# A change to a kernel

A Trainium2 kernel in Tile. Each change is traced through the code before it is run; then its result is given, and at the end why.

## The inputs

From the reference program:

~~~python
D_MODEL = 1024
BATCH = 1
SEQ = 512
DEPTH = 1
PLE_DIM = 256
MIX_WIDTH = D_MODEL
ATTN_WIDTH = MIX_WIDTH // 2
CONV_WIDTH = MIX_WIDTH - ATTN_WIDTH
V_DIM = 64
NOPE_DIM = 64
ROPE_DIM = 32
N_ATTN_HEADS = ATTN_WIDTH // V_DIM
Q_RANK = D_MODEL // 4
KV_RANK = D_MODEL // 4
N_CONV_GROUPS = 8
CONV_K = 3
IN_COLS = Q_RANK + KV_RANK + ROPE_DIM + 3 * CONV_WIDTH
D_FF = ((8 * D_MODEL // 3 + 255) // 256) * 256
ROPE_THETA = 10000.0
Q_BLOCK = 128
EPS = 1e-6
DEPTH_2 = 2
CHUNK = 64
N_MIXERS = 2
RET_HEADS = 4
RET_DK = D_MODEL // RET_HEADS
RET_DV = 2 * RET_DK
RET_QK = RET_HEADS * RET_DK
RET_VW = RET_HEADS * RET_DV
ROPE_BASE = 10000.0
ATT_HEADS = 16
ATT_DH = D_MODEL // ATT_HEADS
PAST_CHUNKS = 8
BAND_PAST = PAST_CHUNKS * CHUNK
BAND = (PAST_CHUNKS + 1) * CHUNK
MAX_REL = 256
REL_TABLE = MAX_REL + CHUNK
D_FF_2 = 4 * D_MODEL
_drawn_inputs = setup_inputs
def setup_inputs(seed=0):
    out = dict(first_inputs(seed))
    for name, value in second_inputs(seed + 1).items():
        if name != "x":
            out[name + "_2"] = value
    return out
def setup_inputs(seed=0):
    import zlib
    import numpy as np
    out = dict(_drawn_inputs(seed))
    spreads = {}
    factors = {'ple_norm': 3.065,
     'mix_norm_g_2': 4.024,
     'ret_gn_g_2': 8.0,
     'att_rel_bias_2': 8.0,
     'mlp_norm_g_2': 3.259}
    for name, (base, spread) in spreads.items():
        noise = np.random.default_rng([zlib.crc32(name.encode()), seed]).standard_normal(out[name].shape)
        drawn = base * np.exp(spread * noise) if base else spread * noise
        out[name] = __import__('jax').numpy.asarray(drawn.astype(out[name].dtype))
    for name, factor in factors.items():
        out[name] = (out[name] * factor).astype(out[name].dtype)
    return out
~~~

## The kernel

This version passes the check below. Parts that the changes do not touch are left out, as marked.

~~~python
from contextlib import ExitStack
import concourse.bass as bass
import concourse.tile as tile
from concourse import mybir
from concourse._compat import with_exitstack
F32 = mybir.dt.float32
F32R = mybir.dt.float32r
I32 = mybir.dt.int32
AF = mybir.ActivationFunctionType
ALU = mybir.AluOpType
AX = mybir.AxisListType
P = 128
T = 512
NT = T // P
D = 1024
KT = D // P
EPS = 1e-6
HW = 80
N_E = (19, 11)
W_OUT = (8, 2, 2, 13, 13)
DOWN = (12, 1, 3, 10, 12)
HC = 100
HE = 60
HT = 30
PER = (14, 10, 6)
OUT = (6, 6)
LAT = (6, 6, 12, 6, 5, 8, 2)
HID = (0, 9)
N_RET = (8, 5)
N_MLP = ((9, 8), (9, 5))
N_CH = (14, 12)
GG = (6, 7, 6)
FIN = (5, 8)
CO = (4, 11)
PER2 = (10,) * 8 + (13, 10, 9) + (10,) * 5 + (3,)
BIG = 1.0e30
MAGIC = 12582912.0
INV2PI = (0.15911865234375, 3.628432750701904e-05, 6.4192136051133275e-09, 1.4246381851990009e-12)
GAINS = [
    ("mix_pre", 8), ("q_norm", 2), ("kv_norm", 2), ("conv_w", 12), ("attn_gn", 4), ("conv_gn", 4),
    ("mix_post", 8), ("ffn_pre", 8), ("ffn_post", 8), ("ple", 8), ("mix0", 8), ("mix1", 8),
    ("ret_gn", 16), ("mlp0", 8), ("mlp1", 8), ("final", 8),
]
GOFF = {}
_n = 0
for _name, _cnt in GAINS:
    GOFF[_name] = _n
    _n += _cnt
NGAIN = _n
@with_exitstack
def kernel_body(
    ctx: ExitStack,
    tc: tile.TileContext,
    xT, pT, pos, gains, ident_c, trig_c, causal_c, rope_c, decay_c, strips,
    w_lat, w_in, w_uqk, w_uv, w_oa, w_oc, w_gu, w_gate, w_up, w_down, w_ple_proj, w_pg, w_ple_gate,
    r_qkg, r_v, r_out, a_qk, a_v, a_out, m_w1, m_w2,
    outT,
):
    nc = tc.nc
    act, dve, pe, sp = nc.scalar, nc.vector, nc.tensor, nc.sync
    const = ctx.enter_context(tc.tile_pool(name="const", bufs=1))
    wpool = ctx.enter_context(tc.tile_pool(name="wpool", bufs=3))
    ppool = ctx.enter_context(tc.tile_pool(name="ppool", bufs=22))
    tpool = ctx.enter_context(tc.tile_pool(name="tpool", bufs=8))
    spool = ctx.enter_context(tc.tile_pool(name="spool", bufs=2))
    dpool = ctx.enter_context(tc.tile_pool(name="dpool", bufs=1, space=bass.MemoryType.DRAM))
    psum = ctx.enter_context(tc.tile_pool(name="psum", bufs=8, space=bass.MemoryType.PSUM))
    ctx.enter_context(tc.manual_schedule(engines={mybir.EngineType.PE}))
    def pair():
        return ppool.tile([P, 2, T], F32R, tag="p", name="pair")
    def tmp(dt=F32):
        return tpool.tile([P, T], dt, tag="t", name="tmp")
    def bank(n=T):
        return psum.tile([P, n], F32, tag="b", name="bank")
    def small(n=NT, dt=F32, tag="sm"):
        return spool.tile([P, n], dt, tag=tag, name="small", bufs=12 if tag == "sm" else 4)
    def f32(ap):
        return ap.bitcast(F32)
    def g_(name, i):
        c = GOFF[name] + i
        return gn[:, c:c + 1]
    def mul(out, a, b):
        dve.tensor_tensor(out=out, in0=a, in1=b, op=ALU.mult)
    def add(out, a, b):
        dve.tensor_tensor(out=out, in0=a, in1=b, op=ALU.add)
    def sub(out, a, b):
        dve.tensor_tensor(out=out, in0=a, in1=b, op=ALU.subtract)
    def copy(out, a):
        act.activation(out, a, AF.Copy)
    def split(dst, src, rows=slice(0, P)):
        copy(dst[rows, 0, :], src[rows, :])
        sub(dst[rows, 1, :], src[rows, :], f32(dst[rows, 0, :]))
    def split_gain(src, gain, dst=None, tok=slice(0, T)):
        dst = pair() if dst is None else dst
        act.activation(dst[:, 0, tok], src[:, tok], AF.Copy, scale=gain)
        dve.scalar_tensor_tensor(out=dst[:, 1, tok], in0=src[:, tok], scalar=gain, in1=f32(dst[:, 0, tok]),
                                 op0=ALU.mult, op1=ALU.subtract)
        return dst
    def apply_norm(dst, src, gain, r):
        dve.scalar_tensor_tensor(out=dst, in0=src, scalar=gain, in1=r, op0=ALU.mult, op1=ALU.mult)
    def weight_tiles(pool=None):
        raw = wpool.tile([P, 8 * P], F32, tag="wr", name="wr")
        return [raw] + [(pool or wpool).tile([P, 8 * P], F32R, tag=t, name=t) for t in ("wh", "wl")]
    def load_weights(t, src, c):
        raw, hi, lo = t
        sp.dma_start(raw[:, c], src[:, c])
        with tc.high_priority(offset=HW):
            copy(hi[:, c], raw[:, c])
            sub(lo[:, c], raw[:, c], f32(hi[:, c]))
    def weights(src, n=8 * P):
        t = weight_tiles()
        load_weights(t, src, slice(0, n))
        return t[1:]
    def rows(src, mt, k0=0, nk=8):
        return src[mt * P:(mt + 1) * P, k0 * P:(k0 + nk) * P]
    def mm3(out, ah, al, bh, bl, start, stop):
        pe.matmul(out, lhsT=ah, rhs=bh, start=start, stop=False)
        pe.matmul(out, lhsT=al, rhs=bh, start=False, stop=False)
        pe.matmul(out, lhsT=ah, rhs=bl, start=False, stop=stop)
    ALL = slice(0, T)
    HALVES = (slice(0, T // 2), slice(T // 2, T))
    def units(out, w, cols, acts, start=True, stop=True, tok=ALL):
        hi, lo = w
        n = len(acts)
        for i, (c, a) in enumerate(zip(cols, acts)):
            mm3(out[:, tok], hi[:, c:c + P], lo[:, c:c + P], a[:, 0, tok], a[:, 1, tok],
                start and i == 0, stop and i == n - 1)
            if i < n - 1:
                yield
    def load4(src, n, acts=None, prepare=None, start=0, pool=None):
        out = []
        for kk in range(start, start + n):
            w = weight_tiles(pool)
            for k in range(2):
                load_weights(w, src[kk * P:(kk + 1) * P, :], slice(k * T, (k + 1) * T))
                if prepare is not None:
                    acts.append(prepare(2 * kk + k))
            out.append(w[1:])
        return out
    def units4(outs, src, acts, prepare=None, loaded=None, tok=ALL, pool=None):
        loaded = [] if loaded is None else loaded
        for kk in range(KT // 2):
            if kk == len(loaded):
                loaded += load4(src, 1, acts, prepare, kk, pool if kk < 3 else None)
            w = loaded[kk]
            for k in range(2):
                a = acts[2 * kk + k]
                for m in range(4):
                    c = slice(k * T + m * P, k * T + (m + 1) * P)
                    mm3(outs[m][:, tok], w[0][:, c], w[1][:, c], a[:, 0, tok], a[:, 1, tok],
                        kk + k == 0, kk == KT // 2 - 1 and k == 1)
                    yield
    def units_tok(outs, src, r0, acts):
        nk = len(acts)
        for kk in range(nk // 2):
            w = weights(src[(r0 + kk) * P:(r0 + kk + 1) * P, :])
            for t in range(NT):
                ts = slice(t * P, (t + 1) * P)
                for k in range(2):
                    a = acts[2 * kk + k]
                    c = slice(k * T, (k + 1) * T)
                    mm3(outs[t], a[:, 0, ts], a[:, 1, ts], w[0][:, c], w[1][:, c],
                        kk + k == 0, 2 * kk + k == nk - 1)
                    if 2 * kk + k < nk - 1 or t < NT - 1:
                        yield
    def pull(gen, n):
        for _ in range(n):
            next(gen, None)
    def drain(gen):
        for _ in gen:
            pass
    K8 = [k * P for k in range(KT)]
    class Norm:
        def __init__(self, n, t0=0, nt=NT, acc=None):
            self.n, self.nt = n, nt
            self.tok = slice(t0 * P, (t0 + nt) * P)
            self.acc, self.r, self.col = acc, None, None
            self.waiting = []
        def square(self, src):
            w = self.nt * P
            if self.acc is None:
                self.acc = tmp()[:, :w]
                act.activation(self.acc, src, AF.Square)
            else:
                t = tmp()[:, :w]
                act.activation(t, src, AF.Square)
                add(self.acc, self.acc, t)
        def column(self):
            ps = bank()
            for t in range(self.nt):
                ts = slice(t * P, (t + 1) * P)
                pe.transpose(ps[:, ts], self.acc[:, ts], ident)
            with tc.high_priority(offset=HC):
                self.root(ps)
        def root(self, ps):
            a, na, u, h, y, w = (small(dt=d, tag=g)[:, :self.nt] for d, g in ((F32, "sm"),) * 4 + ((I32, "smi"), (F32, "sm")))
            dve.tensor_reduce(out=a, in_=ps.rearrange("p (t f) -> p t f", f=P)[:, :self.nt, :], op=ALU.add, axis=AX.X)
            dve.tensor_scalar(a, a, 1.0 / self.n, EPS, ALU.mult, ALU.add)
            dve.tensor_scalar(y, a.bitcast(I32), -0.5, 1595932665.0, ALU.mult, ALU.add)
            dve.tensor_scalar(na, a, -0.703952253, None, ALU.mult)
            y = y.bitcast(F32)
            mul(u, y, y)
            mul(u, u, na)
            dve.scalar_tensor_tensor(out=y, in0=u, scalar=0.703952253 * 2.38924456, in1=y, op0=ALU.add, op1=ALU.mult)
            mul(u, y, y)
            mul(h, u, a)
            dve.tensor_scalar(w, y, 0.375, None, ALU.mult)
            dve.scalar_tensor_tensor(out=h, in0=h, scalar=-10.0 / 3.0, in1=h, op0=ALU.add, op1=ALU.mult)
            dve.scalar_tensor_tensor(out=w, in0=h, scalar=5.0, in1=w, op0=ALU.add, op1=ALU.mult)
            self.col = w
        def spread(self, sbuf=True):
            ps = bank()[:, :self.nt * P]
            for t in range(self.nt):
                pe.transpose(ps[:, t * P:(t + 1) * P], self.col[:, t:t + 1].to_broadcast([P, P]), ident)
            self.r = ps
            if sbuf:
                self.r = spool.tile([P, T], F32, tag="rb", name="rb", bufs=3)
                with tc.high_priority(offset=HC):
                    copy(self.r, ps)
            for f in self.waiting:
                f()
        def then(self, f):
            if self.r is None:
                self.waiting.append(f)
            else:
                f()
        def run(self, gen, a=10, b=8):
            pull(gen, a)
            self.column()
            pull(gen, b)
            self.spread()
    class SplitNorm:
        def __init__(self, n):
            self.whole = Norm(n)
        def square(self, src):
            self.whole.square(src)
        def fold(self):
            acc = self.whole.acc
            self.halves = [Norm(self.whole.n, t, 2, acc[:, t * P:(t + 2) * P]) for t in (0, 2)]
    class Head:
        def __init__(self, qp, kp, rws, strip, scale, vps, c, done, on_act=False, stacked=0):
            self.on_act, self.stacked = on_act, stacked
            self.qp, self.kp, self.rws, self.strip, self.scale = qp, kp, rws, strip, scale
            self.vps, self.c, self.done = vps, c, done
            self.mx, self.sm, self.rs = small(), small(), small()
            self.s = {}
            self.pt = None
        def scores(self, i):
            n = (i + 1) * P
            qs = slice(i * P, n)
            ps = bank()
            qp, kp, rws, col = self.qp, self.kp, self.rws, slice(i, i + 1)
            if self.stacked:
                e = self.stacked - 1
                pe.matmul(ps[:, :n], lhsT=qp[:, e, qs], rhs=kp[0][:, e, :n], start=True, stop=False)
                pe.matmul(ps[:, :n], lhsT=qp[:, e, qs], rhs=kp[1][:, e, :n], start=False, stop=True)
            else:
                mm3(ps[:, :n], qp[rws, 0, qs], qp[rws, 1, qs], kp[rws, 0, :n], kp[rws, 1, :n], True, True)
            s = self.s[i] = tmp()
            dve.tensor_tensor_reduce(out=s[:, :n], in0=ps[:, :n], in1=self.strip[:, T - n:T], scale=-self.scale,
                                     scalar=3.0e38, op0=ALU.add, op1=ALU.min, accum_out=self.mx[:, col])
            act.activation(s[:, :n], s[:, :n], AF.Exp, bias=self.mx[:, col], scale=-1.0,
                           accum_out=self.sm[:, col])
            dve.reciprocal(self.rs[:, col], self.sm[:, col])
            if self.on_act:
                act.activation(s[:, :n], s[:, :n], AF.Copy, scale=self.rs[:, col])
            else:
                dve.tensor_scalar(s[:, :n], s[:, :n], self.rs[:, col], None, ALU.mult)
        def turn(self, i, ptp):
            if self.pt is None:
                self.pt = [ptp.tile([P, 13 * P], F32R, tag=f"pt{e}", name="pt") for e in range(2)]
            pt, s = bank(), self.s.pop(i)
            for j in range(i + 1):
                pe.transpose(pt[:, j * P:(j + 1) * P], s[:, j * P:(j + 1) * P], ident)
            ptv = pt.rearrange("p (j n) -> p j n", j=NT)[:, :i + 1, :]
            o = P if i == 3 else 0
            dh, dl = (t[:, o:o + 12 * P].rearrange("p (j n) -> p j n", j=NT)[:, :i + 1, i * P - o:i * P - o + P]
                      for t in self.pt)
            with tc.high_priority(offset=HT):
                copy(dh, ptv)
                sub(dl, ptv, f32(dh))
        def pv(self):
            po = bank()
            for j in range(NT):
                v = self.vps[j][:, self.c:self.c + P]
                ks = slice(4 * j * P, (3 * j + NT) * P)
                both = (po[:, j * P:], v, self.pt[0][:, ks])
                one = (po[:64, j * P:], v[:, :64], self.pt[1][:, ks])
                for o, a, b in (both, one) if j < NT - 1 else (one, both):
                    pe.matmul(o, lhsT=a, rhs=b, start=j == 0 and a is v, stop=j == NT - 1 and a is v)
            self.done(po)
    def join(dst, po):
        t = tmp()
        copy(t[:64, :], po[64:, :])
        add(dst, po[:64, :], t[:64, :])
    def value_tile(pool, ps, col=None):
        if pool is None:
            v = pair().rearrange("p e t -> p (e t)")
        else:
            v = pool.tile([P, 2 * T], F32R, tag="v", name="v", bufs=4)
        v4 = v.rearrange("p (h e d) -> p h e d", e=2, d=64)
        s3 = ps.rearrange("p (h d) -> p h d", d=64)
        if col is None:
            copy(v4[:, :, 0, :], s3)
            sub(v4[:, :, 1, :], s3, f32(v4[:, :, 0, :]))
        else:
            act.activation(v4[:, :, 0, :], s3, AF.Copy, scale=col)
            dve.scalar_tensor_tensor(out=v4[:, :, 1, :], in0=s3, scalar=col, in1=f32(v4[:, :, 0, :]),
                                     op0=ALU.mult, op1=ALU.subtract)
        return v
    def attention(n, head, fill, per, ptp, last, ahead=lambda h: None):
        prev = None
        for h in range(n + 1):
            cur = head(h) if h < n else None
            if cur:
                cur.scores(3)
                pull(fill, 2)
                cur.scores(2)
            else:
                pull(fill, last)
            if prev:
                prev.pv()
            if cur:
                pull(fill, 1)
                cur.scores(1)
                cur.scores(0)
                if h + 1 < n:
                    ahead(h + 1)
                pull(fill, per(h) - 5)
                cur.turn(3, ptp)
                pull(fill, 1)
                cur.turn(2, ptp)
                pull(fill, 1)
                cur.turn(1, ptp)
                cur.turn(0, ptp)
            prev = cur
    gn = const.tile([P, NGAIN], F32, name="gn", tag="gn")
    xs = []
    for kt in range(KT):
        t = const.tile([P, T], F32, name=f"x{kt}", tag=f"x{kt}")
        xs.append(t)
    warm = small(1)
    dve.memset(warm, 0.0)
    copy(warm, warm)
    ident = const.tile([P, P], F32, name="ident", tag="ident")
    pp, es, n_e, es_t = [], [], Norm(D), []
    def embed_load():
        for k in range(2):
            pr = pair()
            raw = tmp()
            act.dma_start(raw, pT[k * P:(k + 1) * P, :])
            split(pr, raw)
            pp.append(pr)
    def embed(n):
        for mt in range(len(es), len(es) + n):
            if mt % 2 == 0:
                w = weights(w_ple_proj[(mt // 4) * P:(mt // 4 + 1) * P, mt % 4 * 2 * P:(mt % 4 + 2) * 2 * P], 4 * P)
            ps = bank()
            yield from units(ps, w, K8[:2] if mt % 2 == 0 else K8[2:4], pp)
            y = f32(es_t[mt // 2][:, mt % 2, :])
            with tc.high_priority(offset=HE):
                copy(y, ps)
            es.append(y)
            if mt >= 6:
                n_e.square(y)
            yield
    ys, ys_t, mixed = [], [], []
    n_post = SplitNorm(D)
    with tc.tile_pool(name="m1", bufs=1) as m1, tc.tile_pool(name="pt1", bufs=1) as ptp:
        tcst = m1.tile([P, 1], F32, name="tcst", tag="tcst")
        posi = m1.tile([P, 64], I32, name="posi", tag="posi")
        causal = m1.tile([P, T], F32, name="causal", tag="causal")
        n_x = Norm(D)
        hn = []
        nc.gpsimd.dma_start(gn, gains)
        act.dma_start(xs[0], xT[:P, :])
        def first_in(kt):
            if kt > 0:
                sp.dma_start(xs[kt], xT[kt * P:(kt + 1) * P, :])
            if kt == 3:
                sp.dma_start(tcst, trig_c)
                sp.dma_start(posi, pos)
                sp.dma_start(ident, ident_c)
            if kt == KT - 1:
                sp.dma_start(causal, causal_c)
            return split_gain(xs[kt], g_("mix_pre", kt))
        lat_ps = [bank() for _ in range(4)]
        drain(units4(lat_ps, w_lat, hn, first_in))
        for kt in range(KT):
            n_x.square(xs[kt])
        trig = m1.tile([P, T], F32, name="trig", tag="trig")
        def angles():
            posf, ang, k_, fr, acc, al = (m1.tile([P, 64], F32, name=f"a{i}", tag=f"a{i}") for i in range(6))
            ah = m1.tile([P, 64], F32R, name="ah", tag="ah")
            sc = m1.tile([P, 3, 64], F32, name="sc", tag="sc")
            dve.tensor_copy(posf, posi)
            dve.tensor_scalar(ang, posf, tcst[:, 0:1], None, ALU.mult)
            dve.tensor_copy(ah, ang)
            sub(al, ang, f32(ah))
            first = True
            for a, ns in ((f32(ah), 4), (al, 3)):
                for c in INV2PI[:ns]:
                    dve.tensor_scalar(k_, a, c, MAGIC, ALU.mult, ALU.add)
                    dve.tensor_scalar(k_, k_, MAGIC, None, ALU.subtract)
                    t = acc if first else fr
                    dve.scalar_tensor_tensor(out=t, in0=a, scalar=c, in1=k_, op0=ALU.mult, op1=ALU.subtract)
                    if not first:
                        add(acc, acc, fr)
                    first = False
            for i, off in enumerate((0.25, 0.5, 0.0)):
                dve.tensor_scalar(fr, acc, off, None, ALU.add)
                dve.tensor_scalar(k_, fr, MAGIC, None, ALU.add)
                dve.tensor_scalar(k_, k_, MAGIC, None, ALU.subtract)
                sub(sc[:, i, :], fr, k_)
            act.activation(sc, sc, AF.Sin, scale=6.2831850)
            hbm = dpool.tile([8, 16, 3, 64], F32, name="hbm", tag="hbm")
            nc.gpsimd.dma_start(hbm.rearrange("b f i n -> (b f) i n"), sc)
            for q, i in enumerate((0, 0, 1, 2) * 2):
                r0 = 16 * q
                nc.gpsimd.dma_start(trig[r0:r0 + 16, :].rearrange("f (b n) -> f b n", b=8),
                                    hbm[:, :, i, :].rearrange("b f n -> f b n"))
        angles()
# ... lines 423 to 425 left out
        def rotated_keys(i):
            for e, rw in enumerate((slice(64, 128), slice(0, 64))):
                split(keys[i][e], krs[0], rw)
        def first_fill():
            w = weights(rows(w_in, 0))
            ps = bank()
            yield from units(ps, w, K8, hn)
            def key_rope(ps=ps):
                z, z2 = tmp(), tmp()
                kr = m1.tile([P, T], F32, name="kr", tag="kr")
                mul(z, ps, n_x.r)
                mul(z, z, trig)
                copy(z2[0:32, :], z[32:64, :])
                add(kr[0:32, :], z[0:32, :], z2[0:32, :])
                for r0 in (32, 64, 96):
                    copy(kr[r0:r0 + 32, :], kr[0:32, :])
                krs.append(kr)
                rotated_keys(0)
            late.append(key_rope)
            yield
            for c in range(4):
                zz = []
                for part in (1, 2, 0):
                    w = weights(rows(w_in, 1 + 4 * part + c))
                    ps = bank()
                    yield from units(ps, w, K8, hn)
                    def gate(ps=ps, part=part, c=c, zz=zz):
                        if part == 1:
                            zz.append(tmp())
                            copy(zz[0], ps)
                        elif part == 2:
                            u = zz[0]
                            mul(u, ps, u)
                            mul(u, u, r_sq)
                            y = m1.tile([P, T], F32, name=f"conv{c}", tag=f"conv{c}")
                            conv.append(y)
                            dve.tensor_scalar(y, u, g_("conv_w", c), None, ALU.mult)
                            for k in (1, 2):
                                dve.scalar_tensor_tensor(out=y[:, k:], in0=u[:, :T - k],
                                                         scalar=g_("conv_w", 4 * k + c), in1=y[:, k:],
                                                         op0=ALU.mult, op1=ALU.add)
                        else:
                            y = conv[c]
                            mul(y, ps, y)
                            mul(y, y, n_x.r)
                            n_conv.square(y)
                    if vps:
                        gate()
                    else:
                        late.append(gate)
                    yield
# ... lines 477 to 480 left out
        def latents():
            for m in range(4):
                z = tmp()
                mul(z, lat_ps[m], n_x.r)
                n_lat[m // 2].square(z)
                zs.append(z)
        n_x.then(latents)
        n_x.run(fill, *LAT[:2])
        pull(fill, LAT[2])
        n_lat[0].column()
        n_lat[1].column()
        pull(fill, LAT[3])
        for i in (1, 0):
            n_lat[i].spread()
# ... lines 495 to 502 left out
        r_sq = m1.tile([P, T], F32, name="r_sq", tag="r_sq")
# ... lines 504 to 506 left out
        att = [m1.tile([P, T], F32, name=f"att{i}", tag=f"att{i}") for i in range(4)]
# ... lines 508 to 532 left out
        def conv_out():
            for mt in range(KT):
                if mt % 2 == 0:
                    w = weights(rows(w_oc, mt // 2))
                    ys_t.append(pair())
                ps = bank()
                yield from units(ps, w, K8[mt % 2 * 4:mt % 2 * 4 + 4], mixed)
                ys.append(f32(ys_t[-1][:, mt % 2, :]))
                n_conv.then(lambda y=ys[-1], ps=ps: mul(y, ps, n_conv.r))
                yield
# ... lines 543 to 566 left out
        def mla_head(h):
            def done(po):
                join(att[h // 2][64 * (h % 2):64 * (h % 2) + 64, :], po)
                if h % 2:
                    n_att.square(att[h // 2])
            return Head(qs.pop(h), keys[h // 2 % 2][h % 2], slice(0, P), causal, 96 ** -0.5, vps, h * P, done, True)
# ... lines 573 to 593 left out
        def out_unit(mt, ps, w, tok):
            yield from units(ps, w, K8[mt % 2 * 4:mt % 2 * 4 + 4], heads, tok=tok)
            def evacuate():
                y, t = ys[mt][:, tok], tmp()[:, tok]
                mul(t, ps[:, tok], n_att.r[:, tok])
                add(y, y, t)
                (n_post if tok == ALL else n_post.halves[HALVES.index(tok)]).square(y)
            n_att.then(evacuate)
            yield
        def att_out():
            for mt in range(5):
                if mt % 2 == 0:
                    w = weights(rows(w_oa, mt // 2))
                yield from out_unit(mt, bank(), w, ALL)
            ws = [w] + [weights(rows(w_oa, 3))] * 2
            ps3 = [bank() for _ in ws]
            n_post.fold()
            for tok in HALVES:
                for k in range(3):
                    yield from out_unit(5 + k, ps3[k], ws[k], tok)
# ... lines 614 to 619 left out
    ff = tc.tile_pool(name="ff", bufs=3, reuse_waits="tile")
    ffp = ff.__enter__()
    def post_norm_add(norm, ys, gname, nxt):
        tok = norm.tok
        for mt in range(KT):
            t = tmp()
            apply_norm(t[:, tok], ys[mt][:, tok], g_(gname, mt), norm.r)
            add(xs[mt][:, tok], xs[mt][:, tok], t[:, tok])
            nxt(mt, tok)
    def boundary(norm, ys, gname, nxt, fill, counts, src, acts, loaded):
        a, b = norm.halves
        pull(fill, counts[1])
# ... lines 632 to 643 left out
        return banks, units4(banks, src, acts, loaded=loaded, tok=b.tok)
    es_t += [pair(), pair()]
    hn = [pair() for _ in range(KT)]
    def ffn_in(mt, tok):
        split_gain(xs[mt], g_("ffn_pre", mt), hn[mt], tok)
# ... lines 649 to 651 left out
    for mt in range(KT):
# ... lines 653 to 658 left out
    def hidden(hid, pg, pu):
        tg, tu = tmp(), tmp()
        mul(tg, pg, n_x.r)
        act.activation(tg, tg, AF.Silu)
        mul(tu, pu, n_x.r)
        mul(tu, tu, tg)
        pr = pair()
        split(pr, tu)
        hid.append(pr)
    def hidden_group(hid, tiles):
        for i in tiles:
            ps = []
            for src in (w_gate, w_up):
                w = weights(rows(src, i))
                ps.append(bank())
                yield from units(ps[-1], w, K8, hn)
                if src is w_up:
                    n_x.then(lambda ps=ps: hidden(hid, *ps))
                yield
    h0 = 0
    for nh in (8, 8, 6):
# ... lines 680 to 689 left out
        for mt in range(KT - 3 if last else KT):
# ... lines 691 to 693 left out
            if h0 == 0:
                y = ffp.tile([P, T], F32, name=f"f{mt}", tag=f"f{mt}", bufs=1)
# ... lines 696 to 705 left out
            def down_last(norm):
                tok = norm.tok
                for mt in range(KT - 3, KT):
                    w, ps = ws[mt - KT + 3], ps3[mt - KT + 3]
                    yield from units(ps, w, K8[:nh], hid, tok=tok)
                    add(accs[mt][:, tok], accs[mt][:, tok], ps[:, tok])
                    norm.square(accs[mt][:, tok])
                    yield
# ... lines 714 to 721 left out
    def ple_in(mt, tok):
        copy(hx[mt][:, 0, tok], xs[mt][:, tok])
        sub(hx[mt][:, 1, tok], xs[mt][:, tok], f32(hx[mt][:, 0, tok]))
    w4 = load4(w_pg, 1, pool=ffp)
    banks, rest = boundary(n_post, accs, "ffn_post", ple_in, embed(2), DOWN, w_pg, hx, w4)
    def embed_add(ps, mt):
        t = tmp()
        act.activation(t, ps, AF.Sigmoid)
        mul(t, t, es[mt])
        add(xs[mt], xs[mt], t)
    class Next:
        def __init__(self, gname):
            self.gname, self.norm, self.hn = gname, Norm(D), [None] * KT
        def take(self, mt):
            self.hn[mt] = split_gain(xs[mt], g_(self.gname, mt))
            self.norm.square(xs[mt])
    nx = Next("mix0")
    n_e.run(rest, *N_E)
    for mt in range(KT):
        apply_norm(es[mt], es[mt], g_("ple", mt), n_e.r)
    drain(rest)
    for mt in range(KT):
# ... lines 744 to 752 left out
    def mlp(i, now, nxt):
        norm, hn = now.norm, now.hn
        def square_relu(hid, ps):
            t = tmp()
            mul(t, ps, norm.r)
            dve.scalar_tensor_tensor(out=t, in0=t, scalar=0.0, in1=t, op0=ALU.max, op1=ALU.mult)
            pr = pair()
            split(pr, t)
            hid.append(pr)
        def group(hid, grp):
            for j in range(8):
                w = weights(rows(m_w1, i * 32 + grp * 8 + j))
                ps = bank()
                yield from units(ps, w, K8, hn)
                norm.then(lambda ps=ps: square_relu(hid, ps))
                yield
        for grp in range(4):
            hid = []
            gen = group(hid, grp)
            if grp == 0:
                norm.run(gen, *N_MLP[i])
            drain(gen)
            ends = grp == 3 and nxt is None
            for mt in range(KT - 3 if ends else KT):
                w = weights(rows(m_w2, i * KT + mt, grp * 8))
                ps = bank()
                drain(units(ps, w, K8, hid))
                add(xs[mt], xs[mt], ps)
                if ends:
                    final.square(xs[mt])
                elif grp == 3:
                    nxt.take(mt)
            if ends:
                finish(hid, [weights(rows(m_w2, i * KT + mt, grp * 8)) for mt in range(KT - 3, KT)])
    final = SplitNorm(D)
    def finish(hid, ws):
        ps3 = [bank() for _ in ws]
        def product(norm):
            tok = norm.tok
            for w, ps, x in zip(ws, ps3, xs[KT - 3:]):
                yield from units(ps, w, K8, hid, tok=tok)
                add(x[:, tok], x[:, tok], ps[:, tok])
                norm.square(x[:, tok])
                yield
        def output(norm, out):
            tok = norm.tok
            norm.spread(False)
            if norm is b:
                rows_, r = norm.r, tmp()[:, tok]
                norm.spread(False)
                copy(r, norm.r)
            for mt in range(KT):
                o = out[mt // 2][:, mt % 2, tok]
                if norm is a:
                    apply_norm(o, xs[mt][:, tok], g_("final", mt), norm.r)
                elif mt in (5, 7):
                    nc.gpsimd.tensor_tensor(out=o, in0=o, in1=r, op=ALU.mult)
                else:
                    mul(o, o, rows_)
                if mt % 2:
                    dst = outT[(mt - 1) * P:(mt + 1) * P, tok].rearrange("(e p) t -> p e t", e=2)
                    (sp, act)[mt // 2 % 2].dma_start(dst, out[mt // 2][:, :, tok])
# ... lines 815 to 825 left out
        for mt in range(KT):
            act.activation(out[mt // 2][:, mt % 2, b.tok], xs[mt][:, b.tok], AF.Copy, scale=g_("final", mt))
        output(b, out)
    with tc.tile_pool(name="m2", bufs=1, reuse_waits="tile") as m2:
        cs = []
        for i in range(2):
            t = m2.tile([P, T], F32, name=f"rc{i}", tag=f"rc{i}")
# ... lines 833 to 837 left out
        def query_key(h):
            decs[h] = m2.tile([P, T], F32, name="dec", tag="dec", bufs=2)
# ... lines 840 to 843 left out
                def turn(ps=ps):
                    t1, t2, t3 = tmp(), tmp(), tmp()
                    mul(t1, ps[0], cs[0])
                    mul(t2, ps[1], cs[1])
                    sub(t1, t1, t2)
                    mul(t2, ps[0], cs[1])
                    mul(t3, ps[1], cs[0])
                    add(t2, t2, t3)
                    for t in (t1, t2):
                        pr = pair()
                        split(pr, t)
                        qks[h].append(pr)
# ... lines 856 to 862 left out
        def values(h):
# ... lines 864 to 866 left out
            for t in range(NT):
# ... lines 868 to 870 left out
                pr = m2.tile([P, 2, T], F32R, tag="rv", name="rv", bufs=8)
                act.activation(pr[:, 0, :], v, AF.Identity, bias=s)
                dve.scalar_tensor_tensor(out=pr[:, 1, :], in0=v, scalar=s, in1=f32(pr[:, 0, :]),
                                         op0=ALU.add, op1=ALU.subtract)
                vps.append(pr)
            return vps
        def retain(h):
            qk = qks.pop(h)
            pts = []
            for j in range(NT):
                n = T - j * P
                ps = bank()
                ms = slice(j * P, (j + 1) * P)
                for k in range(2):
                    qp, kp = qk[k], qk[2 + k]
                    mm3(ps[:, :n], kp[:, 0, ms], kp[:, 1, ms], qp[:, 0, j * P:], qp[:, 1, j * P:],
                        k == 0, k == 1)
                t = tmp()
                mul(t[:, :n], ps[:, :n], decs[h][:, :n])
                pr = m2.tile([P, 2, T], F32R, tag="rv", name="rv", bufs=8)
                copy(pr[:, 0, :n], t[:, :n])
                sub(pr[:, 1, :n], t[:, :n], f32(pr[:, 0, :n]))
                pts.append(pr)
            return pts
        def outputs(vps, pts, gnorm):
            os_ = []
            for e in range(4):
                po = bank()
                es_ = slice(e * P, (e + 1) * P)
                for j in range(NT):
                    n = T - j * P
# ... lines 902 to 905 left out
                o = f32(ot[:, e % 2, :])
                copy(o, po)
                gnorm.square(po)
                os_.append(o)
            return os_
        def gates(h, gnorm, os_, ys):
            for e in range(4):
                w = weights(rows(r_qkg, 16 + 4 * h + e))
                ps = bank()
                yield from units(ps, w, K8, hn)
                t = tmp()
                mul(t, ps, norm.r)
                act.activation(t, t, AF.Silu)
                def finish(t=t, e=e):
                    mul(t, t, gnorm.r)
                    dve.scalar_tensor_tensor(out=t, in0=os_[e], scalar=g_("ret_gn", 4 * h + e), in1=t,
                                             op0=ALU.mult, op1=ALU.mult)
                    pr = pair()
                    split(pr, t)
                    ys.append(pr)
# ... lines 926 to 929 left out
        norm.run(gen, *N_RET)
        drain(gen)
        for h in range(4):
            if h % 2 == 0:
# ... lines 934 to 937 left out
            gg = gates(h, gnorm, os_, ys)
            pull(gg, GG[0])
            os_ += outputs(vps, pts, gnorm)
            pull(gg, GG[1])
            gnorm.column()
            pull(gg, GG[2])
            gnorm.spread()
            drain(gg)
            if h < 3:
                drain(query_key(h + 1))
            if h % 2:
                for mt in range(KT):
                    w = weights(rows(r_out, mt, 4 * (h - 1)))
                    ps = bank()
                    drain(units(ps, w, K8, ys))
                    add(xs[mt], xs[mt], ps)
                    if h == 3:
                        nx.take(mt)
    now, nx = nx, Next("mix1")
    mlp(0, now, nx)
    with tc.tile_pool(name="m3", bufs=2, reuse_waits="tile") as m3, tc.tile_pool(name="pt3", bufs=1) as ptp:
        norm, hn = nx.norm, nx.hn
        outs, vv, qks = {}, {}, {}
        kls = []
        for i in range(3):
            kl = m3.tile([P, 2, T], F32R, name=f"kl{i}", tag=f"kl{i}", bufs=1)
            for e in range(2):
                nc.gpsimd.memset(f32(kl[64 * (1 - e):64 * (1 - e) + 64, e, :]), 0.0)
            kls.append(kl)
        def values8(c):
            banks = [bank() for _ in range(NT)]
            yield from units_tok(banks, a_v, 4 * c, hn)
            norm.then(lambda: vv.update({c: [value_tile(m3, banks[t], norm.col[:, t:t + 1])
                                             for t in range(NT)]}))
            yield
        def project2(hp):
            qk = []
            for base, sc in ((0, 0.125), (8, 1.0)):
                w = weights(rows(a_qk, base + hp))
                ps = bank()
                yield from units(ps, w, K8, hn)
                t = tmp()
                dve.scalar_tensor_tensor(out=t, in0=ps, scalar=sc, in1=norm.r, op0=ALU.mult, op1=ALU.mult)
                pr = pair()
                for e in range(2):
                    here, there = (slice(0, 64), slice(64, 128))[::1 if e == 0 else -1]
                    copy(pr[here, e, :], t[here, :])
                    if base == 0:
                        sub(pr[there, e, :], t[here, :], f32(pr[here, e, :]))
                    else:
                        copy(pr[there, e, :], t[here, :])
                qk.append(pr)
                if base == 0:
                    yield
            kl = kls[hp % 3]
            for e in range(2):
                rw = slice(64 * e, 64 * e + 64)
                sub(kl[rw, e, :], t[rw, :], f32(pr[rw, e, :]))
            qks[hp] = qk[0], (qk[1], kl)
            yield
        nx = Next("mlp1")
        def output(pairs, final):
            for mt in range(KT):
                w = weights(rows(a_out, mt, pairs[0], len(pairs)), len(pairs) * P)
                ps = bank()
                yield from units(ps, w, K8, [outs[p] for p in pairs])
                add(xs[mt], xs[mt], ps)
                if final:
                    nx.take(mt)
                yield
        def chunk_fill():
            for hp in (2, 3, 4):
                yield from project2(hp)
            yield from values8(1)
            for hp in (5, 6, 7):
                yield from project2(hp)
            yield from output(range(5), False)
        otmp, bias = {}, {}
        def load_strip(h):
            bias[h] = m3.tile([P, T], F32, name="strip", tag="strip", bufs=1)
            act.dma_start(bias[h], strips[h * P:(h + 1) * P, :])
        def chunk_head(h):
            hp, e = h // 2, h % 2
            strip = bias.pop(h)
            rw = slice(64 * e, 64 * e + 64)
            def done(po):
                if e == 0:
                    otmp[hp] = tmp()
                join(otmp[hp][rw, :], po)
                if e == 1:
                    outs[hp] = pair()
                    split(outs[hp], otmp.pop(hp))
            return Head(*qks[hp], rw, strip, 1.0, vv[h // 8], (h % 8) * P, done, False, e + 1)
        gen = values8(0)
        norm.run(gen, *N_CH)
        drain(gen)
        for hp in range(2):
            drain(project2(hp))
        cf = chunk_fill()
        load_strip(0)
        attention(16, chunk_head, cf, lambda h: PER2[h], ptp, PER2[16], load_strip)
        drain(cf)
        drain(output(range(5, 8), True))
    mlp(1, nx, None)
_INS = ["xT", "pT", "pos", "gains", "ident_c", "trig_c", "causal_c", "rope_c", "decay_c", "strips",
        "w_lat", "w_in", "w_uqk", "w_uv", "w_oa", "w_oc", "w_gu", "w_gate", "w_up", "w_down", "w_ple_proj",
        "w_pg", "w_ple_gate",
        "r_qkg", "r_v", "r_out", "a_qk", "a_v", "a_out", "m_w1", "m_w2"]
def _constants():
    import numpy as np
    f32 = np.float32
    half = 16
    inv = (1.0 / np.power(f32(10000.0), np.arange(half, dtype=f32) / f32(half))).astype(f32)
    trig = np.tile(inv, 8).reshape(128, 1)
    p = np.arange(128)[:, None]
    u = np.arange(512)[None, :]
    causal = np.where(u - 384 > p, f32(-BIG), f32(0.0)).astype(f32)
    inv2 = np.exp(-np.log(f32(10000.0)) * np.arange(128, dtype=f32) / f32(128)).astype(f32)
    ang = (np.arange(512, dtype=f32)[None, :] * inv2[:, None]).astype(f32)
    rope = np.concatenate([np.cos(ang), np.sin(ang)], 0).astype(f32)
    dec = []
    for h in range(4):
        lg = np.log1p(-np.exp2(-5.0 - h))
        d = np.exp(lg * np.abs(u - p)) / 16.0
        d = np.where((u // 64) >= (p // 64), d, 0.0)
        dec.append(d)
    decay = np.concatenate(dec, 0).astype(f32)
    return np.eye(128, dtype=f32), trig, causal, rope, decay
def _layout(i):
    import numpy as np
    def tiles(w):
        k, m = w.shape
        return w.reshape(k // 128, 128, m // 128, 128).transpose(2, 1, 0, 3).reshape(m, k)
    def vtiles(w):
        k, m = w.shape
        return w.reshape(k // 256, 2, 128, m // 512, 512).transpose(3, 0, 2, 1, 4).reshape(-1, 1024)
    def halves(w):
        return w.reshape(4, 128, 4, 2, 128).transpose(2, 1, 3, 0, 4).reshape(-1, 1024)
    def pieces(w):
        m = w.shape[1]
        return w.reshape(2, 128, m // 512, 4, 128).transpose(2, 1, 3, 0, 4).reshape(-1, 1024)
    a = {}
    a["xT"] = i["x"][0].T
    a["pT"] = i["p"][0, 0].T
    a["pos"] = np.repeat(i["positions"].reshape(8, 1, 64), 16, 1).reshape(128, 64)
    cols = [i["mix_pre_norm"], i["q_norm"], i["kv_norm"], i["conv_w"], i["attn_group_norm"],
            i["conv_group_norm"], i["mix_post_norm"], i["ffn_pre_norm"], i["ffn_post_norm"], i["ple_norm"],
            i["mix_norm_g_2"], i["ret_gn_g_2"], i["mlp_norm_g_2"], i["final_norm_g_2"]]
    a["gains"] = np.concatenate([c.reshape(-1, 128) for c in cols], 0).T
    a["ident_c"], a["trig_c"], a["causal_c"], a["rope_c"], a["decay_c"] = _constants()
    rb = i["att_rel_bias_2"][0]
# ... lines 1089 to 1124 left out
    a["a_v"] = vtiles(w[:, 2048:])
    a["a_out"] = tiles(i["att_w_out_2"][0])
    a["m_w1"] = np.concatenate([tiles(m) for m in i["mlp_w1_2"]], 0)
    a["m_w2"] = np.concatenate([tiles(m) for m in i["mlp_w2_2"]], 0)
    return a
def kernel(**inputs):
    import numpy as _np
# ... lines 1132 to 1135 left out
    laid = _layout({k: _np.asarray(v) for k, v in inputs.items()})
    nc = _bacc.Bacc("TRN2", target_bir_lowering=False, num_devices=1)
    arrays, args = {}, []
    for name in _INS:
        a = _np.ascontiguousarray(laid[name])
        arrays[f"in_{name}_dram"] = a
        args.append(nc.dram_tensor(f"in_{name}_dram", a.shape, _mybir.dt.from_np(a.dtype), kind="ExternalInput").ap())
    args.append(nc.dram_tensor("out_0_dram", (1024, 512), F32, kind="ExternalOutput").ap())
    with _tile.TileContext(nc) as tc:
        kernel_body(tc, *args)
    r = _run(nc, [arrays], core_ids=[0])
    got = r.results[0]["out_0_dram"]
    return _np.ascontiguousarray(got.T).reshape(1, 512, 1024)
~~~

## The check

Each version is built for the chip and then run in the instruction-level simulator with its race detector on. The run must end, and the outputs must be finite and agree with the reference within bounds. A version can fail by a data race, a semaphore race, a deadlock, NaN or inf, wrong values, a read of memory that it has not written, or a refusal by the build. The simulator fills memory that was never written with NaN and refuses most reads of bytes that still belong to an earlier tile. Tile gives a tile its slot at its first write; tiles of one tag take their slots in the order in which the code first writes them, while other ready work may be reordered; a deadlock over slots is found when the kernel is built.

## Change 1, to the kernel above

~~~diff
--- before.py
+++ after.py
@@ -32,6 +32,7 @@
 GG = (6, 7, 6)
 FIN = (5, 8)
 CO = (4, 11)
+IDLE = 8
 PER2 = (10,) * 8 + (13, 10, 9) + (10,) * 5 + (3,)
 BIG = 1.0e30
 MAGIC = 12582912.0
@@ -132,6 +133,11 @@
         for kk in range(start, start + n):
             w = weight_tiles(pool)
             for k in range(2):
+                if prepare is not None and kk + k == 0:
+                    load_weights(w, src[:P, :], slice(0, P))
+                    acts.append(prepare(0))
+                    load_weights(w, src[:P, :], slice(P, T))
+                    continue
                 load_weights(w, src[kk * P:(kk + 1) * P, :], slice(k * T, (k + 1) * T))
                 if prepare is not None:
                     acts.append(prepare(2 * kk + k))
@@ -175,6 +181,7 @@
             self.n, self.nt = n, nt
             self.tok = slice(t0 * P, (t0 + nt) * P)
             self.acc, self.r, self.col = acc, None, None
+            self.eps = acc is not None
             self.waiting = []
         def square(self, src):
             w = self.nt * P
@@ -184,7 +191,12 @@
             else:
                 t = tmp()[:, :w]
                 act.activation(t, src, AF.Square)
-                add(self.acc, self.acc, t)
+                if self.eps:
+                    add(self.acc, self.acc, t)
+                else:
+                    dve.scalar_tensor_tensor(out=self.acc, in0=self.acc, scalar=self.n * EPS / P, in1=t,
+                                             op0=ALU.add, op1=ALU.add)
+                    self.eps = True
         def column(self):
             ps = bank()
             for t in range(self.nt):
@@ -193,20 +205,20 @@
             with tc.high_priority(offset=HC):
                 self.root(ps)
         def root(self, ps):
-            a, na, u, h, y, w = (small(dt=d, tag=g)[:, :self.nt] for d, g in ((F32, "sm"),) * 4 + ((I32, "smi"), (F32, "sm")))
-            dve.tensor_reduce(out=a, in_=ps.rearrange("p (t f) -> p t f", f=P)[:, :self.nt, :], op=ALU.add, axis=AX.X)
-            dve.tensor_scalar(a, a, 1.0 / self.n, EPS, ALU.mult, ALU.add)
-            dve.tensor_scalar(y, a.bitcast(I32), -0.5, 1595932665.0, ALU.mult, ALU.add)
-            dve.tensor_scalar(na, a, -0.703952253, None, ALU.mult)
+            s, u, y, z, w = (small(dt=d, tag=g)[:, :self.nt] for d, g in
+                             ((F32, "sm"), (F32, "sm"), (I32, "smi"), (F32, "sm"), (F32, "sm")))
+            stt, n = dve.scalar_tensor_tensor, self.n
+            dve.tensor_reduce(out=s, in_=ps.rearrange("p (t f) -> p t f", f=P)[:, :self.nt, :], op=ALU.add, axis=AX.X)
+            half = (n.bit_length() - 1) * 2.0 ** 22
+            dve.tensor_scalar(y, s.bitcast(I32), -0.5, 1595932665.0 + half, ALU.mult, ALU.add)
             y = y.bitcast(F32)
-            mul(u, y, y)
-            mul(u, u, na)
-            dve.scalar_tensor_tensor(out=y, in0=u, scalar=0.703952253 * 2.38924456, in1=y, op0=ALU.add, op1=ALU.mult)
-            mul(u, y, y)
-            mul(h, u, a)
-            dve.tensor_scalar(w, y, 0.375, None, ALU.mult)
-            dve.scalar_tensor_tensor(out=h, in0=h, scalar=-10.0 / 3.0, in1=h, op0=ALU.add, op1=ALU.mult)
-            dve.scalar_tensor_tensor(out=w, in0=h, scalar=5.0, in1=w, op0=ALU.add, op1=ALU.mult)
+            stt(out=u, in0=y, scalar=-0.703952253 * 0.375 / n, in1=y, op0=ALU.mult, op1=ALU.mult)
+            mul(u, u, s)
+            stt(out=z, in0=u, scalar=0.375 * 0.703952253 * 2.38924456, in1=y, op0=ALU.add, op1=ALU.mult)
+            stt(out=u, in0=z, scalar=64.0 / (9.0 * n), in1=z, op0=ALU.mult, op1=ALU.mult)
+            mul(u, u, s)
+            stt(out=u, in0=u, scalar=-10.0 / 3.0, in1=u, op0=ALU.add, op1=ALU.mult)
+            stt(out=w, in0=u, scalar=5.0, in1=z, op0=ALU.add, op1=ALU.mult)
             self.col = w
         def spread(self, sbuf=True):
             ps = bank()[:, :self.nt * P]
@@ -339,9 +351,16 @@
     for kt in range(KT):
         t = const.tile([P, T], F32, name=f"x{kt}", tag=f"x{kt}")
         xs.append(t)
+    act.dma_start(gn, gains)
+    act.dma_start(xs[0], xT[:P, :])
     warm = small(1)
     dve.memset(warm, 0.0)
     copy(warm, warm)
+    idle = wpool.tile([P, 8 * P], F32R, tag="wl", name="idle")
+    dve.memset(f32(idle[:, :T]), 0.0)
+    zero = bank()
+    for _ in range(IDLE):
+        pe.matmul(zero, lhsT=idle[:, :P], rhs=idle[:, :T], start=True, stop=True)
     ident = const.tile([P, P], F32, name="ident", tag="ident")
     pp, es, n_e, es_t = [], [], Norm(D), []
     def embed_load():
@@ -372,8 +391,6 @@
         causal = m1.tile([P, T], F32, name="causal", tag="causal")
         n_x = Norm(D)
         hn = []
-        nc.gpsimd.dma_start(gn, gains)
-        act.dma_start(xs[0], xT[:P, :])
         def first_in(kt):
             if kt > 0:
                 sp.dma_start(xs[kt], xT[kt * P:(kt + 1) * P, :])
@@ -996,22 +1013,33 @@
             qks[hp] = qk[0], (qk[1], kl)
             yield
         nx = Next("mlp1")
-        def output(pairs, final):
+        def output(pairs):
             for mt in range(KT):
                 w = weights(rows(a_out, mt, pairs[0], len(pairs)), len(pairs) * P)
                 ps = bank()
                 yield from units(ps, w, K8, [outs[p] for p in pairs])
                 add(xs[mt], xs[mt], ps)
-                if final:
+                yield
+        def last_output(pairs):
+            for m0 in range(0, KT, 4):
+                parts = []
+                for mt in range(m0, m0 + 4):
+                    w = weights(rows(a_out, mt, pairs[0], len(pairs)), len(pairs) * P)
+                    ps = bank()
+                    parts.append((mt, ps, units(ps, w, K8, [outs[p] for p in pairs])))
+                for _, _, part in parts:
+                    pull(part, len(pairs) - 1)
+                for mt, ps, part in parts:
+                    drain(part)
+                    add(xs[mt], xs[mt], ps)
                     nx.take(mt)
-                yield
         def chunk_fill():
             for hp in (2, 3, 4):
                 yield from project2(hp)
             yield from values8(1)
             for hp in (5, 6, 7):
                 yield from project2(hp)
-            yield from output(range(5), False)
+            yield from output(range(5))
         otmp, bias = {}, {}
         def load_strip(h):
             bias[h] = m3.tile([P, T], F32, name="strip", tag="strip", bufs=1)
@@ -1037,7 +1065,7 @@
         load_strip(0)
         attention(16, chunk_head, cf, lambda h: PER2[h], ptp, PER2[16], load_strip)
         drain(cf)
-        drain(output(range(5, 8), True))
+        last_output(range(5, 8))
     mlp(1, nx, None)
 _INS = ["xT", "pT", "pos", "gains", "ident_c", "trig_c", "causal_c", "rope_c", "decay_c", "strips",
         "w_lat", "w_in", "w_uqk", "w_uv", "w_oa", "w_oc", "w_gu", "w_gate", "w_up", "w_down", "w_ple_proj",
~~~

### Trace

1. Hunks in order.
   - `IDLE = 8` is a new constant.
   - `load4` splits the very first weight load into columns 0:128 and 128:512, with `prepare(0)` between them (tags wr, wh, wl).
   - `Norm` gains `self.eps`, and `square` folds epsilon into the add of the second square.
   - `root` is rewritten with four "sm" tiles and one "smi" tile.
   - The loads of `gn` and `xs[0]` move earlier, and `gn` moves to the ACT queue.
   - A tile `idle` (tag "wl") and a bank `zero` (tag "b") feed eight matmuls.
   - `output` loses its `final` argument, and `last_output` takes the last call, handling output tiles four at a time with "wr", "wh", "wl" and "b" tiles.

2. `load4`, first trip. For kk = 0, k = 0 with `prepare` set, `load_weights(w, src[:P, :], slice(0, P))` writes columns 0:128 and `load_weights(w, src[:P, :], slice(P, T))` writes 128:512. At k = 1 the old line writes 512:1024. For kk = 1 the sum `kk + k` is at least 1, so the old path runs. `acts` receives one entry for each of 0 to 7. The 1024 columns are covered, so every byte that `units4` reads is written.

3. Does `prepare(0)` find its inputs? `first_in(0)` reads `xs[0]` and `g_("mix_pre", 0)` from `gn`. Both are written by `act.dma_start(gn, gains)` and `act.dma_start(xs[0], xT[:P, :])`, now placed after the `xs` loop. The tiles `gn` and `xs` are allocated above these lines. Tile derives the waits from the accesses, so the move leaves no unordered read.

4. `idle` and `zero`. `dve.memset(f32(idle[:, :T]), 0.0)` writes columns 0:512. The matmuls read `idle[:, :P]` and `idle[:, :T]`, all within that range. `zero` is 512 fp32, which is 2 KiB and one bank, and each matmul has `start=True`. Nothing reads `zero`. Both tiles have all their accessors before `lat_ps` takes four banks, so a slot of "wl" and one bank come back once the eight matmuls end. An fp32 view used to zero an F32R tile is also how `kls` is filled. This opening closes.

5. Epsilon. With `acc` None, `eps` starts False. The first square writes `acc`, the second adds `n * EPS / P` per element and sets `eps` True, and later squares add plainly. Over 128 partitions the column sum gains n·EPS, once. The halves made in `fold` get `acc` from the whole norm and start with `eps` True, so nothing is added twice. The visible users square at least twice: two for each latent norm, four for a retention head, eight for width 1024.

6. `root` arithmetic, with s = n·a.
   - The bit seed on s gives about 1/sqrt(s). Adding log2(n)·2^22 multiplies it by sqrt(n) for n = 256, 512 or 1024, so y is about 1/sqrt(a).
   - u = −0.375·0.70395·a·y², then z = 0.375·y1, where y1 is the old refined y.
   - The next u is 64/(9n)·z²·s = 64/9·0.140625·a·y1² = a·y1², the old h.
   - w = (u(u − 10/3) + 5)·z, which equals the old result.
   - The tile count falls from five "sm" to four, within 12 slots. All operands are SBUF except the PSUM input of the reduce, as before.

7. `last_output(range(5, 8))`: `len(pairs)` is 3. For m0 = 0 the first loop runs mt = 0, 1, 2, 3 and calls `weights` each time. `weights` runs at once, not lazily: it allocates through `weight_tiles()` and issues the DMA, copy and subtract. `units(...)` is a generator, so none of its matmuls is issued in that loop. Four wh tiles and four wl tiles are therefore written before any of the matmuls that read them is traced. `wpool` has `bufs=3`, and `weight_tiles` without `pool` takes all three tags from it. Does the fourth set get a slot?

8. PE order of the block. In `units`, n = 3, so it yields after i = 0 and i = 1. `pull(part, len(pairs) - 1)` makes two `next` calls, which issue units 0 and 1. Writing the weight sets W0 to W3, the PE order is: W0 u0, u1; W1 u0, u1; W2 u0, u1; W3 u0, u1; then, from the `drain(part)` loop, W0 u2, W1 u2, W2 u2, W3 u2. The line `tc.manual_schedule(engines={mybir.EngineType.PE})` takes PE out of the scheduler's reordering, so this code order is the PE order.

9. Slots of "wh". W0, W1 and W2 hold slots 0, 1 and 2, after any older tiles are released. W3's first write is `copy(hi[:, c], raw[:, c])`, and it needs the release of W0's wh. That release depends on every accessor of W0, the last being W0 u2, which reads `hi[:, c:c + P]` at column 256. W0 u2 stands on PE behind W3 u0, and W3 u0 reads W3's wh. The cycle is: W3 copy waits for W0 u2, W0 u2 follows W3 u0 on PE, W3 u0 waits for W3 copy.

10. Could another release break the cycle? W1 u2 and W2 u2 stand later than W0 u2, so their slots come free no sooner. "wl" has the same three slots and the same cycle through `sub(lo[:, c], ...)`. "wr" is not the obstacle, since W0's raw is freed by its own copy and subtract. `tc.high_priority` changes rank only and makes no slot. Elsewhere `finish` holds three sets, `KT - 3` to `KT`, which just fits; here there are four.

11. Other resources in the block. Four banks out of eight are taken, which fits. The xs adds and `nx.take(mt)` come after the last unit of each mt, so their data would be right if the block could run. `chunk_fill` now calls `output(range(5))`, matching the new signature. The bodies of `boundary` and part of `finish` are left out and do not touch this cycle.

12. Weighing. The early hunks and the new norm arithmetic hold by the printed lines. The one fault is in `last_output`: four weight sets live at once in three slots, with the first set's last reader placed on PE behind the fourth set's first reader. It is met on every schedule and involves no data values. The forecast is a deadlock over slots of "wh", to be found when the kernel is built.

Verdict before the run: it deadlocks (chance of passing: 3 in 100).

### Result

The version deadlocked.

~~~text
DeadlockException: Deadlock detected!
Tile wh_13283 (needed by I-13286, InstActivation from kernel.py::90) is waiting for a slot of tag 'wh' (without tag= or offset=, a tile's tag is its name) of pool 'wpool' (bufs=3); all of that tag's slots are held by wh_13262, wh_13269, wh_13276.
Tile wr_13366 (needed by I-13369, InstDMACopy from kernel.py::107) is waiting for a slot of tag 'wr' (without tag= or offset=, a tile's tag is its name) of pool 'wpool' (bufs=3); all of that tag's slots are held by wr_13282, wr_13352, wr_13359.
If the tiles on a line above must be live at the same time, raise bufs= for their tag or give some of them another tag.
  line 1172, in kernel: with _tile.TileContext(nc) as tc:
~~~

## Trying a fix

Steps 7 to 9 found this: wh_13283 is W3's, and wh_13262, wh_13269, wh_13276 are W0 to W2. The wr_13366 line is a consequence: W3's raw, wr_13282, cannot be freed. Groups must hold at most three sets, matching `bufs=3` without extra SBUF.

~~~diff
--- before.py
+++ after.py
@@ -1022,7 +1022,7 @@
                 yield
         def last_output(pairs):
-            for m0 in range(0, KT, 4):
+            for m0 in range(0, KT, 3):
                 parts = []
-                for mt in range(m0, m0 + 4):
+                for mt in range(m0, min(m0 + 3, KT)):
                     w = weights(rows(a_out, mt, pairs[0], len(pairs)), len(pairs) * P)
                     ps = bank()
~~~

Groups of 3, 3 and 2 output tiles keep at most three weight sets live. The next group's first copy waits only for W0 u2, which PE issues before any matmul of that next group. Three banks of eight are held, and each of the eight tiles is added and taken once. The remaining risk is a fault in the opening or the norm hunks that the build stop hid; by the printed lines those hold. Chance of passing: 92 in 100.

The patched version passed the check.

The pass confirms that groups of 3, 3 and 2 sets fit the three slots; the patched version was not run on a chip. The patch cures the fault and keeps the delayed third units. It gives up the groups of four: in a full group six units, not eight, precede the first third unit, and four in the last. The opening and norm hunks passed only together with the rest, so none is proven alone.

## Why change 1 failed

The rule comes from the slots of a tile pool and the fixed PE order: a set filled ahead must find a slot whose last reader stands on PE before the new set's first reader. Before the change, `output` issued all of one output tile's units before it called `weights` for the next, so a waiting copy depended only on matmuls already ahead on PE.

On a chip. The build stops while the instructions are being ordered, so no program exists and nothing reaches a chip.

The trace in hindsight. Step 9 decided it, resting on steps 7 and 8, which hold. Step 10 also holds: W0's raw tile is freed by its own copy and subtract, and the earlier raw tiles are not among the holders in the message. The failing run reached no values. The patched version keeps the early hunks on weight loading, epsilon, `root` and `idle`, so its pass supports steps 2 to 6 in the simulator, for all of them together.

To carry over. When a loop creates lazy matmul generators but loads their weights eagerly, count the sets whose first matmul stands on PE before the first set's last matmul, the first set included, and compare that with the tag's `bufs`. A set that is only filled early, and first read after that last matmul, can wait for the slot without a cycle.
